# A change to a kernel

A Trainium2 kernel in raw Bass. Each change is traced through the code before it is run; then its result is given, and at the end why.

## The inputs

From the reference program:

~~~python
D_MODEL = 2048
BATCH = 1
SEQ = 256
DEPTH = 2
N_MIXERS = 2
N_S5 = (DEPTH + 1) // 2
N_DSA = DEPTH // 2
S5_GROUP = 16
S5_GROUPS = D_MODEL // S5_GROUP
S5_STATE = 64
DT_MIN = 0.001
DT_MAX = 0.1
N_HEADS = 16
HEAD_DIM = D_MODEL // N_HEADS
IDX_HEADS = 16
IDX_DIM = 64
TOPK_MAX = 256
Q_BLOCK = 128
ROPE_THETA = 10000.0
DSA_IN = 3 * D_MODEL + IDX_HEADS * IDX_DIM + IDX_HEADS + IDX_DIM
D_FF = ((8 * D_MODEL // 3 + 255) // 256) * 256
ALPHA = (2.0 * DEPTH) ** 0.25
BETA = (8.0 * DEPTH) ** -0.25
LN_EPS = 1e-5
kernel_name = "hybrid_s5_dsa_deepnorm_adaln"
_drawn_inputs = setup_inputs
def setup_inputs(seed: int = 0) -> dict:
    key = jax.random.key(seed)
    ks = jax.random.split(key, 24)
    f32 = jnp.float32
    D = D_MODEL
    def nrm(k, shape, scale):
        return jax.random.normal(k, shape, f32) * scale
    x = nrm(ks[0], (BATCH, SEQ, D), 1.0)
    c = nrm(ks[1], (BATCH, D), 1.0)
    positions = (jax.random.randint(ks[2], (BATCH, 1), 0, 4096) + jnp.arange(SEQ)[None, :]).astype(jnp.int32)
    ada_w = nrm(ks[3], (DEPTH, D, 6 * D), 0.1 * D ** -0.5)
    ada_b = nrm(ks[4], (DEPTH, 6 * D), 0.01)
    ln_g = 1.0 + nrm(ks[5], (DEPTH, 2, D), 0.02)
    ln_b = nrm(ks[6], (DEPTH, 2, D), 0.02)
    s5_in_w = nrm(ks[7], (N_S5, D, D), D ** -0.5)
    n_idx = jnp.arange(S5_STATE, dtype=f32)
    s5_a_re = -0.5 * jnp.exp(nrm(ks[8], (N_S5, S5_GROUPS, S5_STATE), 0.05))
    s5_a_im = math.pi * n_idx + nrm(ks[9], (N_S5, S5_GROUPS, S5_STATE), 0.05)
    s5_log_dt = jax.random.uniform(ks[10], (N_S5, S5_GROUPS), f32, math.log(DT_MIN), math.log(DT_MAX))
    s5_b_re = nrm(ks[11], (N_S5, S5_GROUPS, S5_STATE, S5_GROUP), (2 * S5_GROUP) ** -0.5)
    s5_b_im = nrm(ks[12], (N_S5, S5_GROUPS, S5_STATE, S5_GROUP), (2 * S5_GROUP) ** -0.5)
    s5_c_re = nrm(ks[13], (N_S5, S5_GROUPS, S5_GROUP, S5_STATE), S5_STATE ** -0.5)
    s5_c_im = nrm(ks[14], (N_S5, S5_GROUPS, S5_GROUP, S5_STATE), S5_STATE ** -0.5)
    s5_d = nrm(ks[15], (N_S5, D), 1.0)
    s5_glu_w = nrm(ks[16], (N_S5, D, 2 * D), D ** -0.5)
    s5_glu_w = s5_glu_w.at[:, :, :D].multiply(BETA)
    s5_glu_b = nrm(ks[17], (N_S5, 2 * D), 0.01)
    dsa_in_w = nrm(ks[18], (N_DSA, D, DSA_IN), D ** -0.5)
    dsa_out_w = nrm(ks[19], (N_DSA, D, D), BETA * D ** -0.5)
    ffn_w_in = nrm(ks[20], (DEPTH, D, 2 * D_FF), D ** -0.5)
    ffn_w_out = nrm(ks[21], (DEPTH, D_FF, D), BETA * D_FF ** -0.5)
    return {"x": x, "c": c, "positions": positions, "ada_w": ada_w, "ada_b": ada_b,
            "ln_g": ln_g, "ln_b": ln_b, "s5_in_w": s5_in_w, "s5_a_re": s5_a_re, "s5_a_im": s5_a_im,
            "s5_log_dt": s5_log_dt, "s5_b_re": s5_b_re, "s5_b_im": s5_b_im, "s5_c_re": s5_c_re,
            "s5_c_im": s5_c_im, "s5_d": s5_d, "s5_glu_w": s5_glu_w, "s5_glu_b": s5_glu_b,
            "dsa_in_w": dsa_in_w, "dsa_out_w": dsa_out_w, "ffn_w_in": ffn_w_in, "ffn_w_out": ffn_w_out}
def setup_inputs(seed=0):
    import zlib
    import numpy as np
    out = dict(_drawn_inputs(seed))
    spreads = {}
    factors = {'ada_b': 4.95,
     's5_a_re': 64.0,
     's5_a_im': 36.584,
     's5_log_dt': 37.856,
     's5_b_re': 48.496,
     's5_b_im': 51.208,
     's5_c_re': 49.584,
     's5_c_im': 49.576,
     's5_glu_b': 8.0}
    for name, (base, spread) in spreads.items():
        noise = np.random.default_rng([zlib.crc32(name.encode()), seed]).standard_normal(out[name].shape)
        drawn = base * np.exp(spread * noise) if base else spread * noise
        out[name] = __import__('jax').numpy.asarray(drawn.astype(out[name].dtype))
    for name, factor in factors.items():
        out[name] = (out[name] * factor).astype(out[name].dtype)
    return out
~~~

## The kernel

This version passes the check below. Parts that the changes do not touch are left out, as marked.

~~~python
from contextlib import ExitStack
import numpy as np
import concourse.bass as bass
from concourse import mybir
F32 = mybir.dt.float32
F32R = mybir.dt.float32r
I32 = mybir.dt.int32
ALU = mybir.AluOpType
ACT = mybir.ActivationFunctionType
AXX = mybir.AxisListType.X
ds = bass.ds
P = 128
SEQ = 256
TOK = SEQ // P
D = 2048
# ... lines 16 to 29 left out
NB = 512
UK = 2
RING = 4
CW = 1024
HALVES = D // CW
AW = 512
AU = D // P
VUNITS = HALVES * AU
FRONT = 2 * VUNITS
# ... lines 39 to 45 stand in the diff
          (6 * G, 1, 5 * D, 1, None)]
CHUNKS = SEQ // 2
HALF = CHUNKS // 2
LEAD = 16
PAIRS = GROUPS // 2
TWO_PI = 6.283185307179586
C1 = 6.28125
C2 = float(np.float32(int((TWO_PI - C1) * 2 ** 21) / 2 ** 21))
# ... lines 54 to 60 left out
    for at, dim in ((0, HD), (HD // 2, IDX_DIM)):
# ... lines 62 to 68 left out
def build(nc, x, c, positions, ada_w, ada_b, ln_g, ln_b, s5_in_w, s5_a_re, s5_a_im, s5_log_dt, s5_b_re, s5_b_im,
          s5_c_re, s5_c_im, s5_d, s5_glu_w, s5_glu_b, dsa_in_w, dsa_out_w, ffn_w_in, ffn_w_out, consts, out):
    ctx = ExitStack()
    with ctx:
        K = 1024
# ... lines 74 to 78 left out
        for name, size in (("xz", 16 * K), ("aT_hi", 16 * K), ("aT_lo", 16 * K), ("w_raw", 16 * K), ("w_hi", 16 * K),
                           ("w_lo", 16 * K), ("hT_hi", 16 * K), ("hT_lo", 16 * K), ("growA", 8 * K), ("growB", 8 * K),
                           ("ada_raw", 16 * K), ("ada_acc", 4 * K), ("brow", 4 * K), ("lnrow", 8 * K), ("stgA", 4 * K),
                           ("stgB", 4 * K), ("uT", 16 * K), ("ident", 512), ("ones", 512), ("parT", 512),
                           ("sin", 768), ("cos", 768), ("modcol", 768), ("phase", 3 * K), ("small", 768)):
            region(name, size)
        base = (nc.sbuf_base + 31) // 32 * 32
        ctx.enter_context(nc.sbuf_tensor("slab", [P, top[0] // 4], F32))
        def at(name, where, shape, dtype=F32, plus=0):
            return nc.alloc_sbuf_tensor_at(name, shape, dtype, offset=base + MAP[where] + plus)
# ... lines 89 to 93 left out
        w_raw = at("w_raw", "w_raw", [P, RING, UK, NB])
        w_hi = at("w_hi", "w_hi", [P, RING, UK, NB], F32R)
        w_lo = at("w_lo", "w_lo", [P, RING, UK, NB], F32R)
        w_hi_more = at("w_hi_more", "uT", [P, RING, UK, NB], F32R)
        w_lo_more = at("w_lo_more", "ada_raw", [P, RING, UK, NB], F32R)
        last_row = at("last_row", "hT_hi", [P, 4, 2, NB])
        grow = at("grow", "growA", [P, 2 * D])
        ada_raw = at("ada_raw", "ada_raw", [P, ARING, AW])
# ... lines 102 to 107 stand in the diff
        lnrow = at("lnrow", "lnrow", [P, 2, 2, NB])
        glub = at("glub", "lnrow", [P, 2, NB])
        stg = [at("stgA", "stgA", [P, TOK, NB]), at("stgB", "stgB", [P, TOK, NB])]
        ident = at("ident", "ident", [P, P])
        ones = at("ones", "ones", [P, P])
        parT = at("parT", "parT", [P, P])
        sin_t = at("sin_t", "sin", [P, 192])
# ... lines 115 to 117 left out
        dcol = at("dcol", "small", [P, KT], plus=64)
        scol = at("scol", "small", [P, KT], plus=128)
        bcol = at("bcol", "small", [P, KT], plus=192)
        stats = at("stats", "small", [P, TOK, 4, 6], plus=256)
        mv = at("mv", "small", [P, TOK, 2], plus=448)
        rstd = at("rstd", "small", [P, TOK, 2], plus=480)
        wic = at("wic", "small", [P, TOK, IDX_HEADS], plus=512)
        soft = at("soft", "small", [P, 4, 4], plus=640)
        uT = at("uT", "uT", [P, KT, SEQ])
        st = at("st", "w_hi", [P, CHUNKS, 2, 4, 2, 8])
        Btab = [[at(f"B{d}_{ri}_tab", w, [P, KT, P], plus=ri * 8 * K) for ri in range(2)] for d, w in ((0, "aT_hi"), (1, "aT_lo"))]
        Ctab = [[at(f"C{d}_{ri}_tab", "growB", [P, KT, P], plus=(2 * d + ri) * 8 * K) for ri in range(2)] for d in range(2)]
        K0 = at("K0", "lnrow", [P, KT, P])
        prod = at("prod", "phase", [P, 2, 2, 4, 2, 8])
        tmp = at("tmp", "phase", [P, 2, 4, 2, 8], plus=1024)
        square = at("square", "phase", [P, 3, PAIRS])
        lam1 = at("lam1", "phase", [P, 2, PAIRS], plus=1536)
        lam4 = at("lam4", "phase", [P, 2, 2, 4, 2, 8], plus=2048)
        Bnat = [at("Bnat_re", "w_hi", [P, STATE, GSIZE]), at("Bnat_im", "w_hi", [P, STATE, GSIZE], plus=4 * K)]
        Cnat = [at("Cnat_re", "w_hi", [P, KT, STATE], plus=8 * K), at("Cnat_im", "w_hi", [P, KT, STATE], plus=12 * K)]
        Bbar = [at("Bbar_re", "w_lo", [P, GSIZE, 2, STATE]), at("Bbar_im", "w_lo", [P, GSIZE, 2, STATE], plus=8 * K)]
        Btmp = [at("Btmp0", "aT_hi", [P, STATE, GSIZE]), at("Btmp1", "aT_hi", [P, STATE, GSIZE], plus=4 * K)]
        Bdiag = [at("Bdiag_re", "hT_hi", [P, PAIRS, 2, GSIZE]), at("Bdiag_im", "hT_hi", [P, PAIRS, 2, GSIZE], plus=8 * K)]
        Cmask = [at("Cmask_re", "hT_lo", [P, KT, 2, STATE]), at("Cmask_im", "hT_lo", [P, KT, 2, STATE], plus=8 * K)]
        BLdiag = [at("BLdiag_re", "w_lo", [P, PAIRS, 2, GSIZE]), at("BLdiag_im", "w_lo", [P, PAIRS, 2, GSIZE], plus=8 * K)]
        wide_tmp = [at("wide_tmp0", "w_hi", [P, PAIRS, 2 * GSIZE]), at("wide_tmp1", "w_hi", [P, PAIRS, 2 * GSIZE], plus=8 * K)]
        scratch = [0]
        def pre(name, shape, dtype=F32):
            t = at(name, "uT", shape, dtype, plus=scratch[0])
# ... lines 147 to 157 left out
        staged = [at(f"staged{n}", "uT", [P, 4, SEQ], plus=scratch[0] + n * 4 * K) for n in range(2)]
# ... lines 159 to 177 left out
        assert scratch[0] <= 16 * K
# ... lines 179 to 181 left out
        kiT = at("kiT", "phase", [P, SEQ], plus=2048)
# ... lines 183 to 185 left out
        score = at("score", "hT_hi", [P, 2, SEQ], plus=2 * K)
        relu = at("relu", "hT_hi", [P, 2, SEQ], plus=4 * K)
        off = at("off", "hT_hi", [P, TOK, SEQ], plus=6 * K)
        best = at("best", "hT_hi", [P, 8], plus=8 * K)
        logit = at("logit", "stgA", [P, 2, SEQ])
        prob = at("prob", "stgA", [P, 2, SEQ], plus=2 * K)
        probT = at("probT", "stgB", [P, 2, SEQ])
        PS = [ctx.enter_context(nc.psum_tensor("psA", [P, TOK, NB], F32)),
              ctx.enter_context(nc.psum_tensor("psB", [P, TOK, NB], F32))]
        T = ctx.enter_context(nc.psum_tensor("psT", [P, 2, NB], F32))
        M = ctx.enter_context(nc.psum_tensor("psM", [P, 2, NB], F32))
        def sem(name):
            return ctx.enter_context(nc.semaphore(name))
        w_landed = [sem(f"w_landed{n}") for n in range(RING)]
        w_hi_ready, w_lo_ready, w_used = sem("w_hi_ready"), sem("w_lo_ready"), sem("w_used")
# ... lines 201 to 207 stand in the diff
        T_full, T_hi, T_free = sem("T_full"), sem("T_hi"), sem("T_free")
        rope_ready, rows_landed, row_used = sem("rope_ready"), [sem("rows_landed0"), sem("rows_landed1")], sem("row_used")
        glub_landed, sigmoid_done = sem("glub_landed"), sem("sigmoid_done")
        xn_ready, scale_ready, h_hi, h_ready = sem("xn_ready"), sem("scale_ready"), sem("h_hi"), sem("h_ready")
        var_ready, std_ready = sem("var_ready"), sem("std_ready")
        gained, half_full, last_landed = sem("gained"), sem("half_full"), sem("last_landed")
        dve = sem("dve")
        const_ready, constants = sem("const_ready"), sem("constants")
        x_landed, in_landed, b_landed, cm_landed = sem("x_landed"), sem("in_landed"), sem("b_landed"), sem("cm_landed")
        pe_prep, act_prep, dve_prep = sem("pe_prep"), sem("act_prep"), sem("dve_prep")
        bu_full, bu_read_act, bu_read_dve = sem("bu_full"), sem("bu_read_act"), sem("bu_read_dve")
        rec, y_full, y_read, gelu_done, g_hi, s5_done = (
            sem("rec"), sem("y_full"), sem("y_read"), sem("gelu_done"), sem("g_hi"), sem("s5_done"))
        gbias_landed, gate_ready, gate_full, gate_done = sem("gbias_landed"), sem("gate_ready"), sem("gate_full"), sem("gate_done")
        idx_full, idx_relu, idx_read, sel_ready = sem("idx_full"), sem("idx_relu"), sem("idx_read"), sem("sel_ready")
        lg_full, lg_ready, exp_done, p_ready, pT_full, pT_ready, o_full, o_hi, o_ready = (
            sem("lg_full"), sem("lg_ready"), sem("exp_done"), sem("p_ready"), sem("pT_full"), sem("pT_ready"),
            sem("o_full"), sem("o_hi"), sem("o_ready"))
        out_ready, out_landed = sem("out_ready"), sem("out_landed")
# ... lines 227 to 237 left out
        glu = Run("glu", 4, s5_glu_w[0], (D, 0), ada=[(0, 3, 0)], before="s5")
        runs = [s5_in, glu]
# ... lines 240 to 258 left out
        unit = turn = hs = aT_parts = norms = 0
        roped = 1
        use = [0, 0]
        for r in runs:
# ... lines 263 to 269 left out
            r.unit, r.turn, r.use, r.roped, r.aT0 = unit, turn, list(use), roped, aT_parts
            unit += r.per * r.n
# ... lines 272 to 278 left out
        UNITS, TURNS, NORMS = unit, turn, norms
        AHEAD = RING - 1
        def splits_last(r):
            return r is runs[-1] or runs[runs.index(r) + 1].before == "ln"
        def split(r, i, s):
            return (s == 1 and i == r.n - 1 and splits_last(r)) or (s == 0 and i == 0 and r.before == "ln")
        def next_of(r):
            return None if r is runs[-1] else runs[runs.index(r) + 1]
        slots, tenants, held = [], [], [-1] * (2 * RING)
        for r in runs:
            for i in range(r.n):
                for n in range(r.per):
                    slot = min(range(2 * RING if split(r, i, n // r.units) else RING), key=lambda k: (held[k], -k))
                    slots.append(slot)
                    tenants.append(held[slot])
                    held[slot] = len(slots) - 1
        def high(u):
            return w_hi[:, slots[u]] if slots[u] < RING else w_hi_more[:, slots[u] - RING]
        def low(u):
            return w_lo[:, slots[u]] if slots[u] < RING else w_lo_more[:, slots[u] - RING]
        def ready_at(sent, place, most, end):
            upto = sent
            while upto < end and upto < sent + most and tenants[upto] < place:
                upto += 1
            return range(sent, upto)
        def filled_to(r):
            return r.unit + r.n * r.per if r is s5_in or splits_last(r) else UNITS
# ... lines 306 to 309 left out
        def not_gates(q):
            return sum(streamed(k)[3] is None for k in range(q))
        def ada_at(n, per):
            return [k for k in range(AU) if 1 + k * (per - 5) // AU == n]
        def col_place(a):
            if a < FRONT:
                half, n = divmod(a, VUNITS)
                return n % 2, n // 2, half
            v, n = divmod(a, VUNITS)
            k, half = divmod(n, HALVES)
            return v, k, half
# ... lines 321 to 331 stand in the diff
        def glu_after(n):
            return max(a for a in range(COLS) if col_slots[a] == n) + 1
        def input_bank(n, g):
            return (T, M)[g // 2][:, g % 2] if n % 2 else PS[g // 2][:, g % 2]
        def inputs_read(n):
            return (2 * n, 2 * n) if n <= 4 else (8 + 4 * (n - 4), 8)
        def rec_after(half, c):
            n = c - 1 + LEAD * half
            if n < LEAD:
                return 3 * n + 3
            if n < CHUNKS - 1:
                return 3 * LEAD + 6 * (n - LEAD) + 5 + half
            return 3 * LEAD + 6 * (CHUNKS - 1 - LEAD) + 3 * (n - CHUNKS + 2)
# ... lines 345 to 353 left out
        def closes(r):
            return r is runs[-1] or bool(runs[runs.index(r) + 1].before)
        def product(r, i, s):
            if r is s5_in and i + s == 0:
                return r.unit + crossed.index((r.units - 1, 0)) + 1
            return r.unit + i * r.per + (s + 1) * r.units
# ... lines 360 to 363 left out
        def _(sp):
            sp.dma_start(cst[:], consts).then_inc(in_landed, 16)
            sp.dma_start(cdn[0:KT], c.rearrange("b (t p) -> (b t) p", p=P)).then_inc(in_landed, 16)
            sp.dma_start(cdn[KT:2 * KT], s5_d.rearrange("b (t p) -> (b t) p", p=P)).then_inc(in_landed, 16)
            sp.dma_start(parn[0:64], ln_g.rearrange("i j (t p) -> (i j t) p", p=P)).then_inc(in_landed, 16)
            sp.dma_start(parn[64:128], ln_b.rearrange("i j (t p) -> (i j t) p", p=P)).then_inc(in_landed, 16)
            sp.dma_start(a_re[:], s5_a_re[0]).then_inc(in_landed, 16)
            sp.dma_start(a_im[:], s5_a_im[0]).then_inc(in_landed, 16)
            sp.dma_start(ldt[:], s5_log_dt[0].rearrange("(g o) -> g o", o=1)).then_inc(in_landed, 16)
            for row, c0 in ((0, 0), (32, 3 * D)):
                for layer in range(DEPTH):
                    sp.dma_start(biasn[64 * layer + row:64 * layer + row + 32],
                                 ada_b[layer, c0:c0 + 2 * D].rearrange("(a p) -> a p", p=P)).then_inc(bias_landed, 16)
            sp.dma_start(pos_i[:], positions.rearrange("b (a p) -> p (b a)", p=P), allow_slow_non_contiguous=True).then_inc(in_landed, 16)
            def ada_unit(q, k):
                chunk0, layer, c0, _, _ = streamed(q)
                u = q * AU + k
                if u >= ARING:
                    sp.wait_ge(ada_used, u - ARING + 1)
                sp.dma_start(ada_raw[:, k % ARING],
                             ada_w[layer, k * P:(k + 1) * P, c0 + (q - chunk0) * AW:c0 + (q - chunk0 + 1) * AW]
                             ).then_inc(ada_landed[k % ARING], 16)
            def col_unit(a):
                v, k, half = col_place(a)
                c0 = (D, 0, 2 * D, 4 * D, 3 * D)[v] + half * CW
                if col_tenant(a) >= 0:
                    sp.wait_ge(col_used, col_tenant(a) + 1)
                sp.dma_start(col_tile(a), ada_w[0, k * P:(k + 1) * P, c0:c0 + CW]).then_inc(col_landed[col_slot(a)[0]], 16)
            def w_unit(r, i, n):
                s, k = divmod(n, r.units)
                if r is s5_in and i == 0:
                    k, s = crossed[n]
                row = r.row + k * UK * P
                col = r.col[s] + i * r.step
                slot = (r.unit + i * r.per + n) % RING
                sp.dma_start(w_raw[:, slot, :, 0:r.width],
                             r.w[row:row + UK * P, col:col + r.width].rearrange("(k p) n -> p k n", p=P)
                             ).then_inc(w_landed[slot], 16)
            sp.dma_start(Bnat[0][:], s5_b_re[0]).then_inc(b_landed, 16)
            sp.dma_start(Bnat[1][:], s5_b_im[0]).then_inc(b_landed, 16)
            for a in range(MIXED):
                col_unit(a)
                if a == 3:
                    for ri, src in ((0, s5_c_re), (1, s5_c_im)):
                        sp.dma_start(Cnat[ri][:], src[0].rearrange("(t g) q n -> (g q) t n", g=8)).then_inc(cm_landed, 16)
                if a == AU:
                    sp.dma_start(xz[:], x.rearrange("b (a p) d -> p (b a) d", p=P)).then_inc(x_landed, 16)
            for n in range(8):
                if n < RING:
                    sp.wait_ge(col_used, MIXED - CRING + n + 1)
                else:
                    sp.wait_ge(w_lo_ready, n - RING + 1)
                w_unit(s5_in, 0, n)
                for a in range(MIXED + sum(beside[:max(0, n - 1)]), MIXED + sum(beside[:n])):
                    col_unit(a)
            for r in runs:
# ... lines 420 to 430 stand in the diff
                            sp.wait_ge(w_lo_ready, u - RING + 2)
                        elif u >= 8 and not (r is glu and i == 0 and n == r.units):
                            sp.wait_ge(w_lo_ready, u - RING + 1)
                        if u >= 8:
                            w_unit(r, i, n)
                        if q is not None:
                            first = r is glu and i == 0
                            if first and n == RING:
                                sp.wait_ge(y_full, 4)
                            if i == 1 and n == 0 and r.before == "ln":
                                sp.wait_ge(w_used, product(r, 0, 0))
# ... lines 442 to 446 left out
            for n in range(4 * TOK):
                t, chunk = divmod(n, 4)
                sp.wait_ge(out_ready, n + 1)
                sp.dma_start(out.rearrange("b (a p) d -> p (b a) d", p=P)[:, t, chunk * NB:(chunk + 1) * NB],
                             xz[:, t, chunk * NB:(chunk + 1) * NB]).then_inc(out_landed, 16)
            sp.wait_ge(out_landed, 16 * 4 * TOK)
        @block.gpsimd
        def _(pool):
            nc.gpsimd.memset(ident[:], 0.0).then_inc(const_ready, 1)
            nc.gpsimd.memset(ones[:], 1.0).then_inc(constants, 1)
            pool.wait_ge(const_ready, 1)
            nc.gpsimd.affine_select(out=ident[:], in_=ident[:], compare_op=ALU.not_equal, fill=1.0, base=0,
# ... lines 459 to 461 left out
            def load_brow(q):
                chunk0, layer, c0, gate, _ = streamed(q)
                if gate is None:
# ... lines 465 to 468 left out
                pool.dma_start(brow[:], ada_b[layer:layer + 1, c0:c0 + AW].to_broadcast([P, AW])).then_inc(brow_landed, 16)
            def load_rows(norm, chunk):
                if 4 * norm + chunk >= 2:
                    pool.wait_ge(row_used, 4 * norm + chunk - 1)
                for which, src in ((0, ln_g), (1, ln_b)):
                    pool.dma_start(lnrow[:, chunk % 2, which],
                                   src[norm // 2, norm % 2:norm % 2 + 1, chunk * NB:(chunk + 1) * NB].to_broadcast([P, NB])
                                   ).then_inc(rows_landed[chunk % 2], 16)
            for r in runs:
                if r.before == "ln":
                    if r.norm == 0:
                        pool.wait_ge(ps_free[1], glu.use[1] + glu.n)
# ... lines 481 to 484 left out
                if r is glu:
                    pool.wait_ge(col_used, FRONT + 1)
                    for j in range(4):
                        pool.dma_start(gate_bias[32 * j:32 * j + 32], ada_b[0:1, 2 * D + j * NB:2 * D + (j + 1) * NB].to_broadcast([32, NB])
                                       ).then_inc(gbias_landed, 16)
                    pool.wait_ge(y_full, 4)
                if r is attn_out:
                    pool.wait_ge(w_used, r.unit)
# ... lines 493 to 498 left out
                for i in range(r.n):
                    q = chunk_of(r, i)
                    if r.kind == "glu":
                        pool.wait_ge(ps_free[1], r.use[1] + i)
                        for which, c0 in ((0, D), (1, 0)):
                            pool.dma_start(glub[:, which], s5_glu_b[0:1, c0 + i * NB:c0 + (i + 1) * NB].to_broadcast([P, NB])).then_inc(glub_landed, 16)
                    if q is not None:
                        load_brow(q)
            pool.wait_ge(w_used, runs[-1].unit)
# ... lines 508 to 513 left out
        def _(act):
            sent = [0]
            def hi_unit(u):
                act.wait_ge(w_landed[u % RING], (u // RING + 1) * 16)
                if tenants[u] >= 0:
                    act.wait_ge(w_used, tenants[u] + 1)
                elif slots[u] >= RING:
                    act.wait_ge(s5_done, 8)
                nc.scalar.activation(high(u), w_raw[:, u % RING], ACT.Copy).then_inc(w_hi_ready, 1)
                sent[0] = u + 1
# ... lines 524 to 531 left out
            nc.scalar.activation(csil[:], T[:, 0, 0:KT], ACT.Silu).then_inc(act_prep, 1)
            nc.scalar.activation(dcol[:], T[:, 0, KT:2 * KT], ACT.Copy)
            nc.scalar.activation(modcol[:], T[:, 0, 2 * P:3 * P], ACT.Copy).then_inc(bias_ready, 1)
            nc.scalar.activation(parT[:], T[:, 0, P:2 * P], ACT.Copy).then_inc(act_prep, 1)
# ... lines 536 to 538 left out
            def table(n):
# ... lines 540 to 542 left out
                nc.scalar.activation(tab[:, 4 * j:4 * j + 4, :], PS[n % 2][:, n // 2 % 2].rearrange("p (j m) -> p j m", m=P),
                                     ACT.Copy).then_inc(act_prep, 1)
            def read_row(half):
                act.wait_ge(col_used, (half + 1) * VUNITS)
                nc.scalar.activation(front_row[:, half], M[:, 0], ACT.Copy).then_inc(rows_read, 1)
# ... lines 548 to 557 left out
            def h_high(g):
                act.wait_ge(T_free, s5_in.hturn + g + 1)
                nc.scalar.activation(hT_hi[:, 4 * g:4 * g + 4], staged[g % 2][:], ACT.Copy).then_inc(h_hi, 1)
# ... lines 561 to 573 left out
            def half_h(r, t, g):
# ... lines 575 to 580 left out
                for j in range(4):
                    k = 4 * g + j
                    ins = nc.scalar.activation(h32[:, j], T[:, g % 2, j * P:(j + 1) * P], ACT.Identity,
# ... lines 584 to 586 left out
                nc.scalar.activation(hT_hi[:, 4 * g:4 * g + 4, t * P:(t + 1) * P], h32, ACT.Copy).then_inc(h_hi, 1)
            def across(r):
                new = next_of(r)
                finish(r, r.n - 1, 0)
                end = r.unit + r.n * r.per
                hi_to(end - r.units, r.units, end)
                if new is None:
# ... lines 594 to 596 left out
                u = new.unit
                hi_unit(u)
                std(new.norm, 0)
                hi_unit(u + 1)
                half_h(new, 0, 0)
                hi_unit(u + 2)
                half_h(new, 0, 1)
                hi_unit(u + 3)
                half_h(new, 0, 2)
                hi_unit(u + 4)
                half_h(new, 0, 3)
                hi_unit(u + 5)
                std(new.norm, 1)
                hi_unit(u + 6)
                half_h(new, 1, 0)
                hi_unit(u + 7)
                for g in range(1, 4):
                    half_h(new, 1, g)
                hi_to(u + new.units - 1, AHEAD, UNITS)
            def read_T(r, i, k, dst, hi=False):
                act.wait_ge(T_full, r.turn + i * r.turns + (k + 1))
                n = dst.shape[1] if len(dst.shape) > 2 else 1
                src = T[:].rearrange("p a (b t) -> p (a b) t", t=SEQ)
                src = src[:, 0:n] if len(dst.shape) > 2 else src[:, 0]
                ins = nc.scalar.activation(dst, src, ACT.Copy)
                ins.then_inc(T_hi if hi else T_free, 1)
            def gelu(n):
                act.wait_ge(y_read, n + 1)
                part = (uT[:, 8:16, 0:P], uT[:, 0:8, :], uT[:, 8:16, P:2 * P])[n]
                nc.scalar.activation(part, part, ACT.Gelu_apprx_tanh).then_inc(gelu_done, 1)
            def g_high(k):
                act.wait_ge(gelu_done, 2 + k // 4)
                nc.scalar.activation(hT_hi[:, 2 * k:2 * k + 2], uT[:, 2 * k:2 * k + 2], ACT.Copy).then_inc(g_hi, 1)
            def s5():
                act.wait_ge(w_used, glu.unit)
                for n in range(8):
                    act.wait_ge(bu_full, n + 1)
# ... lines 634 to 652 stand in the diff
                for k in range(4, 8):
                    g_high(k)
            def attention():
                n = 0
                for t in range(TOK):
                    for h in range(IDX_HEADS):
                        act.wait_ge(idx_full, n + 1)
                        if n >= 2:
                            act.wait_ge(idx_read, n - 1)
                        else:
                            act.wait_ge(w_used, attn_out.unit)
                        nc.scalar.activation(relu[:, n % 2, 0:(t + 1) * P], PS[h % 2][:, h // 2 % 2, 0:(t + 1) * P],
                                             ACT.Relu, scale=IDX_DIM ** -0.5).then_inc(idx_relu, 1)
                        n += 1
                for a in range(TOK * HEADS + 2):
# ... lines 668 to 674 left out
                    if 1 <= a <= TOK * HEADS:
# ... lines 676 to 678 left out
                        nc.scalar.activation(probT[:, b % 2, 0:N], T[:, b % 2, 0:N], ACT.Copy).then_inc(pT_ready, 1)
                    if a >= 5 and a % 4 == 1:
# ... lines 681 to 683 left out
                        nc.scalar.activation(hT_hi[:, h:h + 4, t * P:(t + 1) * P],
                                             M[:, g % 2].rearrange("p (h t) -> p h t", t=P), ACT.Copy).then_inc(o_hi, 1)
            def finish(r, i, s):
                if r.kind in ("u", "v") or (r.kind == "ff" and s == 0):
                    act.wait_ge(w_used, product(r, i, s))
                if r.kind == "u":
                    nc.scalar.activation(stg[s][:], PS[s][:], ACT.Copy).then_inc(ps_free[s], 1)
                if r.kind == "ff" and s == 0:
                    act.wait_ge(ps_free[1], r.use[1] + i)
                    nc.scalar.activation(stg[0][:], PS[0][:], ACT.Silu).then_inc(ps_free[0], 1)
                if r.kind == "glu" and s == 0:
                    act.wait_ge(ps_free[0], r.use[0] + i + 1)
                    nc.scalar.activation(stg[0][:], stg[0][:], ACT.Sigmoid).then_inc(sigmoid_done, 1)
                if r.kind == "v":
                    nc.scalar.activation(v[:, :, cols(i, s)], PS[s][:], ACT.Copy).then_inc(ps_free[s], 1)
# ... lines 699 to 751 left out
        def _(vec):
# ... lines 753 to 759 left out
            def lo_unit(u):
                vec.wait_ge(w_hi_ready, u + 1)
                V.tensor_tensor(low(u), w_raw[:, u % RING], high(u).bitcast(F32), ALU.subtract).then_inc(w_lo_ready, 1)
                sent[0] = u + 1
# ... lines 764 to 909 left out
            def masked(n):
                vec.wait_ge(pe_prep, 28 + n)
                V.tensor_tensor(K0[:, 4 * n:4 * n + 4], PS[n % 2][:, n // 2 % 2].rearrange("p (j m) -> p j m", m=P),
                                cst[:, 98:98 + P].unsqueeze(1).to_broadcast([P, 4, P]), ALU.mult).then_inc(dve_prep, 1)
# ... lines 914 to 948 left out
                ins = V.tensor_tensor(stg[1][:, t], PS[1][:, t], other, ALU.add if r.kind == "glu" else ALU.mult)
# ... lines 950 to 959 left out
            def gated(i):
                vec.wait_ge(sigmoid_done, i + 1)
                vec.wait_ge(gate_done, 4)
# ... lines 963 to 975 left out
            def across(r):
# ... lines 977 to 1018 left out
                lo_to(u + new.units - 1, AHEAD, UNITS)
            def affine(norm, chunk, scale):
                vec.wait_ge(rows_landed[chunk % 2], 32 * (2 * norm + chunk // 2 + 1))
                part = xz[:, :, chunk * NB:(chunk + 1) * NB]
                gain, bias = (lnrow[:, chunk % 2, w].unsqueeze(1).to_broadcast([P, TOK, NB]) for w in range(2))
# ... lines 1024 to 1028 left out
            def states(slot):
                halves = [h for h in range(2) if 1 <= slot + 1 - LEAD * h < CHUNKS]
                for h in halves:
                    c = slot + 1 - LEAD * h
                    if c > 1:
                        vec.wait_ge(rec, rec_after(h, c - 1))
                    state = st[:, c - 1, h].rearrange("p g r f -> p (g r f)").unsqueeze(1).to_broadcast([P, 2, PAIRS])
                    V.tensor_tensor(prod[:, :, h].rearrange("p w g r f -> p w (g r f)"), state,
                                    lam4[:, :, h].rearrange("p w g r f -> p w (g r f)"), ALU.mult).then_inc(rec, 1)
                for h in halves:
                    c = slot + 1 - LEAD * h
                    vec.wait_ge(rec, rec_after(h, c) - 2 * len(halves))
                    V.tensor_tensor(tmp[:, h], prod[:, :, h, :, 0].rearrange("p w g f -> p g w f"),
                                    prod[:, :, h, :, 1].rearrange("p w g f -> p g w f"), ALU.add).then_inc(rec, 1)
                for h in halves:
                    c = slot + 1 - LEAD * h
                    vec.wait_ge(rec, rec_after(h, c) - len(halves))
                    state = st[:, c, h].rearrange("p g r f -> p (g r f)")
                    V.tensor_tensor(state, tmp[:, h].rearrange("p g w f -> p (g w f)"), state, ALU.add).then_inc(rec, 1)
            def skip(n):
                vec.wait_ge(y_full, (1, 3, 4)[n])
                for f in range(0 if n == 1 else 8, 8 if n == 1 else 16):
                    if n == 1:
                        src, tok = PS[f // 4][:, f // 2 % 2, f % 2 * SEQ:(f % 2 + 1) * SEQ], slice(0, SEQ)
                    else:
                        src, tok = T[:, f // 4 % 2, f % 4 * P:(f % 4 + 1) * P], slice(n // 2 * P, (n // 2 + 1) * P)
# ... lines 1055 to 1057 left out
                ins.then_inc(y_read, 1)
# ... lines 1059 to 1062 left out
            def s5():
# ... lines 1064 to 1070 left out
                for slot in range(CHUNKS - 1 + LEAD):
                    if slot == LEAD:
                        vec.wait_ge(bu_read_act, 24)
                    states(slot)
                    if slot == 66:
                        vec.wait_ge(col_used, 3 * VUNITS)
                        vec.wait_ge(gbias_landed, 64)
                        V.scalar_tensor_tensor(out=gate_row[:], in0=M[:, 0], scalar=1.0, in1=gate_bias[:], op0=ALU.add, op1=ALU.add
                                               ).then_inc(gate_ready, 1)
# ... lines 1080 to 1089 stand in the diff
            def rope(r, i, s, heads, half, table):
                vec.wait_ge(w_used, product(r, i, s))
                vec.wait_ge(T_full, r.turn + i * r.turns + (s - 1 if s else -1) if r.kind != "ki" else r.turn)
                vec.wait_ge(rope_ready, r.roped + i * r.blocks + s)
                c0 = IDX_HEADS if r.kind == "ki" else 0
                wide = heads * 2 * half
                for t in range(TOK):
                    at0 = t * half + (0 if table == "h" else 2 * (HD // 2))
                    shape = [P, heads, 2, half]
                    cosb, sinb = (w[:, at0:at0 + half].unsqueeze(1).unsqueeze(1).to_broadcast(shape) for w in (cos_t, sin_t))
                    src = PS[s][:, t, c0:c0 + wide].rearrange("p (h x d) -> p h x d", x=2, d=half)
# ... lines 1101 to 1111 left out
            def attention():
# ... lines 1113 to 1145 left out
                for a in range(A + 1):
                    if a < A:
# ... lines 1148 to 1152 left out
                        link(V.scalar_tensor_tensor(out=logit[:, a % 2, 0:N], in0=PS[a % 2][:, a // 2 % 2, 0:N], scalar=HD ** -0.5,
# ... lines 1154 to 1166 left out
            def finish(r, i, s):
                full = r.use[s] + i + 1
                if r.kind == "z":
# ... lines 1170 to 1173 left out
                    V.tensor_tensor(stg[s][:], PS[s][:], g, ALU.mult).then_inc(ps_free[s], 1)
# ... lines 1175 to 1194 left out
                if r.kind == "ff" and s == 1:
                    vec.wait_ge(ps_free[0], r.use[0] + i + 1)
                    vec.wait_ge(w_used, product(r, i, 1))
                    V.tensor_tensor(stg[1][:], stg[0][:], PS[1][:], ALU.mult).then_inc(ps_free[1], 1)
# ... lines 1199 to 1263 left out
        def _(pe):
            MM = nc.tensor.matmul
# ... lines 1266 to 1287 left out
            def col_units(first, end):
                for a in range(first, end, HALVES):
                    v, k, _ = col_place(a)
                    if a < FRONT:
                        if a == VUNITS:
                            pe.wait_ge(rows_read, 1)
                        for w in range(2):
                            pe.wait_ge(col_landed[col_slot(a + w)[0]], col_slot(a + w)[1])
                        for w in range(2):
                            for b in range(2):
                                row = 32 * (2 * w + b)
                                ins = MM(M[row:row + 32, 0], csil[:, k:k + 1].to_broadcast([P, 32]),
                                         col_tile(a + w)[:, b * NB:(b + 1) * NB], start=k == 0, stop=k == AU - 1)
                            ins.then_inc(col_used, 1)
                        continue
                    if v == 2 and k == 0:
                        pe.wait_ge(bu_read_act, inputs_read(8)[0])
                    if v == 4 and k == 0:
                        pe.wait_ge(gate_ready, 1)
                    for half in range(HALVES):
                        pe.wait_ge(col_landed[col_slot(a + half)[0]], col_slot(a + half)[1])
                    for half in range(HALVES):
                        for b in range(2):
                            row = 32 * (2 * half + b)
                            ins = MM(M[row:row + 32, v % 2], csil[:, k:k + 1].to_broadcast([P, 32]),
                                     col_tile(a + half)[:, b * NB:(b + 1) * NB], start=k == 0, stop=k == AU - 1)
                        ins.then_inc(col_used, 1)
# ... lines 1315 to 1332 left out
            nc.tensor.transpose(T[:, 0, P:2 * P], parn[:], ident[:]).then_inc(pe_prep, 1)
# ... lines 1334 to 1336 left out
            nc.tensor.transpose(T[:, 1, 0:P], lam_twice[0][:].rearrange("p a n -> p (a n)"), ident[:]).then_inc(pe_prep, 1)
            nc.tensor.transpose(T[:, 1, P:2 * P], lam_twice[1][:].rearrange("p a n -> p (a n)"), ident[:]).then_inc(pe_prep, 1)
# ... lines 1339 to 1380 left out
            for n in range(16, 24):
                if n < 20:
                    col_units(8 + 2 * n, 10 + 2 * n)
                table(n)
            def crossing():
                pe.wait_ge(act_prep, 29)
                for n in range(s5_in.per):
                    k, s = crossed[n]
                    if 0 < n < 8:
                        col_units(MIXED + sum(beside[:n - 1]), MIXED + sum(beside[:n]))
# ... lines 1391 to 1402 left out
            def inputs(n):
# ... lines 1404 to 1410 left out
                for f2 in range(2):
                    f = 2 * n + f2
                    for ri in range(2):
                        for d in range(2):
                            for g in range(4):
                                rows, c0 = slice(32 * g, 32 * g + 32), (2 * f2 + ri) * CHUNKS
                                ins = MM(input_bank(n, g)[:, c0 + d:c0 + CHUNKS], Btab[d][ri][rows, f, :],
# ... lines 1418 to 1420 left out
            def outputs(n, between):
                half, c0 = ((1, 0), (0, 0), (0, HALF), (1, HALF))[n]
                def place(f, d):
                    if half:
                        return T[:, f // 4 % 2, (f % 4 * 2 + d) * HALF:(f % 4 * 2 + d + 1) * HALF]
                    return PS[f // 4][:, f // 2 % 2, (f % 2 * 2 + d) * CHUNKS + c0:(f % 2 * 2 + d) * CHUNKS + c0 + HALF]
                per = 4 if half else 2
                for f in range(8 * half, 8 * half + 8):
                    MM(place(f, 1), K0[:, f], uT[:, f, 2 * c0 + 1:2 * (c0 + HALF):2], start=n != 2 and f % per == 0, stop=False)
                pe.wait_ge(rec, rec_after(half, c0 + HALF - 1))
                for f in range(8 * half, 8 * half + 8):
                    for d in range(2):
                        for ri in range(2):
                            for g in range(4):
                                rows = slice(32 * g, 32 * g + 32)
                                ins = MM(place(f, d)[rows], Ctab[d][ri][:, f, rows], st[:, c0:c0 + HALF, half, g, ri, f % 8],
                                         start=False, stop=n != 1 and f % per == per - 1 and d + ri == 2)
                    if f % 2:
                        col_units(between, between + 2)
                        between += 2
                ins.then_inc(y_full, 1)
# ... lines 1442 to 1460 stand in the diff
                pe.wait_ge(T_free, attn_out.turn)
                pe.wait_ge(ps_free[0], attn_out.use[0])
                pe.wait_ge(ps_free[1], attn_out.use[1])
                for t in range(TOK):
                    N = (t + 1) * P
                    for h in range(IDX_HEADS):
                        if n >= 4:
                            pe.wait_ge(idx_relu, n - 3)
                        rows = slice(64 * (h % 2), 64 * (h % 2) + 64)
                        MM(PS[h % 2][:, h // 2 % 2, 0:N], qiT[rows, h // 2, t * P:(t + 1) * P], kiT[rows, 0:N],
# ... lines 1471 to 1475 left out
                def logits(a):
# ... lines 1477 to 1480 left out
                    MM(PS[a % 2][:, a // 2 % 2, 0:N], qkT[:, h, t * P:(t + 1) * P], qkT[:, HEADS + h, 0:N],
# ... lines 1482 to 1484 left out
                for a in range(A + 2):
                    if a + 2 < A:
                        logits(a + 2)
                    if 1 <= a <= A:
# ... lines 1489 to 1492 left out
                        for k in range(b // HEADS + 1):
                            ins = nc.tensor.transpose(T[:, b % 2, k * P:(k + 1) * P], prob[:, b % 2, k * P:(k + 1) * P], ident[:])
                        ins.then_inc(pT_full, 1)
                    if a >= 2:
# ... lines 1497 to 1501 left out
                        for k in range(t + 1):
                            ins = MM(M[:, b // 4 % 2, b % 4 * P:(b % 4 + 1) * P], v[:, k, h * P:(h + 1) * P],
# ... lines 1504 to 1506 left out
            def turn(r, i, s):
# ... lines 1508 to 1512 left out
                if r.kind == "ki":
                    pe.wait_ge(rope_ready, r.roped + 1)
                    pe.wait_ge(T_free, r.turn)
                    for t in range(TOK):
                        ins = nc.tensor.transpose(T[:, 0, t * P:(t + 1) * P], stg[0][:, t, 0:P], ident[:])
                    ins.then_inc(T_full, 1)
            def operands(r, i, s, k, t=None):
                if r.kind == "z" and r.before is None:
                    pe.wait_ge(T_free, ff_turn + k // 2 + 1)
                    return aT_hi, aT_lo
                if r.kind == "glu":
# ... lines 1524 to 1528 left out
                elif r.before == "ln":
                    pe.wait_ge(h_ready, r.h0 + 4 * (TOK - 1 if t is None else t) + k // 2 + 1)
# ... lines 1531 to 1539 left out
            def across(r):
# ... lines 1541 to 1557 left out
                for t in range(TOK):
                    for k in range(new.units):
# ... lines 1560 to 1565 left out
                        if t == 0:
                            pe.wait_ge(w_lo_ready, new.unit + k + 1)
# ... lines 1568 to 1626 left out
~~~

## The check

Each version is built for the chip and then run in the instruction-level simulator with its race detector on. The run must end, and the outputs must be finite and agree with the reference within bounds. A version can fail by a data race, a semaphore race, a deadlock, NaN or inf, wrong values, a read of memory that it has not written, or a refusal by the build. The simulator fills memory that was never written with NaN and refuses most reads of bytes that still belong to an earlier tile. The race detector takes semaphore waits and drains, with what follows from them, as order. Queue order serves between TensorE's matmuls and transposes, except in the row-tile case below; on another engine it does not order a compute instruction's write after an earlier compute instruction's read, whatever the distance. It also counts as data races, when nothing orders them, two engines on one PSUM bank and 32-partition quadrant, reads included; two matmuls from different row tiles of one tiling mode into one bank and quadrant; and two Pool instructions in which different Q7 cores both read or both write the same 16 partitions, the cores being counted from each operand's start partition. A wait on an engine's compute instruction covers its earlier compute instructions. Most reads of SBUF or PSUM bytes last written under another tensor's name are refused, padding included.

## Change 1, to the kernel above

~~~diff
--- before.py
+++ after.py
@@ -39,7 +39,10 @@
 COLS = 5 * VUNITS
 CRING = 8
 MIXED = FRONT - AU
-GROW_UNITS = 56
+GROW_UNITS = 72
+STATE_UNITS = 80
+STATE_SLOTS = (11, 10, 9, 8, 13, 12, 6, 11, 10, 9, 8, 13, 12, 6, 2, 3)
+TILES = 14
 ARING = 8
 G = D // AW
 STREAM = [(0, 0, 5 * D, 1, None), (G, 1, 2 * D, 0, None), (2 * G, 1, 0, None, 4 * KT), (4 * G, 1, 3 * D, None, 6 * KT),
@@ -102,6 +105,7 @@
         ada_acc = at("ada_acc", "ada_acc", [P, AW])
         brow = at("brow", "brow", [P, AW])
         col_raw = [at("col_raw0", "w_raw", [P, 4, CW]), at("col_raw1", "growA", [P, 2, CW]), at("col_raw2", "stgA", [P, 2, CW])]
+        col_raw += [at("col_raw3", "w_lo", [P, 4, CW]), at("col_raw4", "w_hi", [P, 2, CW])]
         late_row = at("late_row", "stgB", [P, 2, NB])
         gate_row = at("gate_row", "stgB", [P, NB])
         gate_bias = at("gate_bias", "stgB", [P, NB], plus=2 * K)
@@ -201,7 +205,7 @@
         ada_landed = [sem(f"ada_landed{n}") for n in range(ARING)]
         ada_used, brow_landed, chunk_summed, chunk_stored = (sem("ada_used"), sem("brow_landed"), sem("chunk_summed"),
                                                           sem("chunk_stored"))
-        col_landed = [sem(f"col_landed{n}") for n in range(CRING)]
+        col_landed = [sem(f"col_landed{n}") for n in range(TILES)]
         rows_read, rows_turned, cols_added = sem("rows_read"), sem("rows_turned"), sem("cols_added")
         col_used, bias_landed, bias_ready = sem("col_used"), sem("bias_landed"), sem("bias_ready")
         ps_free = [sem("psA_free"), sem("psB_free")]
@@ -321,11 +325,14 @@
         col_slots = [a % CRING if a < MIXED else CRING // 2 + a % (CRING // 2) for a in range(FRONT)]
         beside = (4, 4, 4, 2, 2, 0, 0, 0)
         crossed = [(k, s) for k in range(6) for s in range(2)] + [(6, 0), (7, 0), (6, 1), (7, 1)]
-        col_slots += [m % 7 if m < GROW_UNITS else (0, 1, 2, 3, 6)[(m - GROW_UNITS) % 5] for m in range(COLS - FRONT)]
+        col_slots += [m % 7 if m < GROW_UNITS else (0, 1, 2, 3, 6)[(m - GROW_UNITS) % 5] for m in range(STATE_UNITS)]
+        col_slots += STATE_SLOTS
         def col_slot(a):
             return col_slots[a], 16 * col_slots[:a + 1].count(col_slots[a])
         def col_tile(a):
             n = col_slot(a)[0]
+            if n >= CRING:
+                return col_raw[3][:, n - 8] if n < 12 else col_raw[4][:, n - 12]
             return col_raw[0][:, n] if n < RING else col_raw[n // 2 - 1][:, n % 2]
         def col_tenant(a):
             return max((b for b in range(a) if col_slots[b] == col_slots[a]), default=-1)
@@ -420,11 +427,20 @@
                 if r is glu:
                     sp.wait_ge(w_lo_ready, glu.unit)
                     for a in range(FRONT, COLS):
+                        if a == FRONT + STATE_UNITS:
+                            sp.wait_ge(y_full, 2)
+                            sp.wait_ge(rec, rec_after(1, HALF + 1))
+                        if a == COLS - 8:
+                            for n in range(2):
+                                sp.wait_ge(col_used, glu_after(n))
+                                w_unit(glu, 0, n)
                         col_unit(a)
                 for i in range(r.n):
                     q = chunk_of(r, i)
                     for n in range(r.per):
                         u = r.unit + i * r.per + n
+                        if r is glu and i == 0 and n < 2:
+                            continue
                         if r is glu and i == 0 and n < RING:
                             sp.wait_ge(col_used, glu_after(n))
                         elif r is glu and i == 0 and n == r.units - 1:
@@ -634,19 +650,21 @@
                     for g in range(2 if n < 4 else 4):
                         out_, in_ = states_of(n, g)
                         nc.scalar.activation(out_, in_, ACT.Copy).then_inc(bu_read_act, 1)
+                gelu(0)
                 act.wait_ge(col_used, FRONT + GROW_UNITS)
                 for j in range(4):
                     act.wait_ge(gate_full, j + 1)
-                    nc.scalar.activation(grow[:, j * NB:(j + 1) * NB], PS[j // 2][:, j % 2], ACT.Copy).then_inc(gate_done, 1)
-                gelu(0)
+                    nc.scalar.activation(grow[:, j * NB:(j + 1) * NB], T[:, j % 2], ACT.Copy).then_inc(gate_done, 1)
                 act.wait_ge(col_used, 4 * VUNITS)
                 nc.scalar.activation(late_row[:, 0], M[:, 1], ACT.Copy).then_inc(rows_read, 1)
                 gelu(1)
-                for n in range(AHEAD):
+                for n in range(2):
                     hi_unit(glu.unit + n)
                 act.wait_ge(y_full, 4)
                 for k in range(4):
                     g_high(k)
+                act.wait_ge(col_used, glu_after(13))
+                hi_unit(glu.unit + 2)
                 gelu(2)
                 act.wait_ge(col_used, 5 * VUNITS)
                 nc.scalar.activation(late_row[:, 1], M[:, 0], ACT.Copy).then_inc(rows_read, 1)
@@ -1080,10 +1098,13 @@
                     if slot == 108:
                         skip(0)
                 skip(1)
-                for n in range(AHEAD):
+                for n in range(2):
+                    vec.wait_ge(col_used, glu_after(11 - n))
                     lo_unit(glu.unit + n)
                 g_low(0)
                 g_low(1)
+                vec.wait_ge(col_used, glu_after(9))
+                lo_unit(glu.unit + 2)
                 skip(2)
                 for k in range(2, 8):
                     g_low(k)
@@ -1442,19 +1463,20 @@
             def s5():
                 for n in range(8):
                     inputs(n)
-                col_units(FRONT, FRONT + 44)
+                col_units(FRONT, FRONT + 56)
+                outputs(0, FRONT + 56)
+                outputs(1, FRONT + 64)
+                pe.wait_ge(y_read, 1)
                 pe.wait_ge(gate_ready, 1)
                 for j in range(4):
-                    ins = MM(PS[j // 2][:, j % 2], ident[:, 32 * j:32 * j + 1].to_broadcast([P, P]), gate_row[:], start=True, stop=True)
-                    ins.then_inc(gate_full, 1)
-                col_units(FRONT + 44, FRONT + 56)
-                outputs(0, FRONT + 56)
-                pe.wait_ge(gate_done, 4)
-                outputs(1, FRONT + 64)
+                    if j == 2:
+                        pe.wait_ge(gate_done, 2)
+                    MM(T[:, j % 2], ident[:, 32 * j:32 * j + 1].to_broadcast([P, P]), gate_row[:], start=True, stop=True
+                       ).then_inc(gate_full, 1)
                 col_units(FRONT + 72, FRONT + 76)
                 outputs(2, FRONT + 76)
                 col_units(FRONT + 84, FRONT + 88)
-                pe.wait_ge(y_read, 1)
+                pe.wait_ge(gate_done, 4)
                 outputs(3, FRONT + 88)
             def attention():
                 n = 0
~~~

### Trace

1. Hunks in order.
- Constants: `GROW_UNITS` 56→72, `STATE_UNITS` 80, 16 `STATE_SLOTS`, `TILES` 14.
- New tiles: `col_raw3` at w_lo (4 tiles of 4 KiB) and `col_raw4` at w_hi (2 tiles).
- `col_landed` grows to 14 semaphores.
- `col_slots` and `col_tile` are extended.
- SP: waits on `y_full` 2 and `rec` before unit FRONT+80. `w_unit(glu, 0, 0..1)` is issued at a = COLS-8, with a `continue` for n < 2.
- ACT: `gelu(0)` is moved up, gate copies read T, and the third high unit comes later.
- DVE: the low units wait on `col_used`, and the third comes later.
- PE: gate matmuls go to T after `outputs(1)`.

2. Sizes. VUNITS = 2·16 = 32, FRONT = 64, COLS = 160. COLS-FRONT = 96 = 80+16, so every unit has a slot. With m = a-64:
- m 72..79 take 0,1,2,3,6,0,1,2.
- m 80..95 take 11,10,9,8,13,12,6,11,10,9,8,13,12,6,2,3.

The largest slot is 13 and there are 14 semaphores. Tiles 8..11 give `col_raw3[:, 0..3]`, and 12..13 give `col_raw4[:, 0..1]`. The indices fit.

3. PE coverage: m 0..55, 56..63 in `outputs(0)`, 64..71 in `outputs(1)`, 72..75, 76..83 in `outputs(2)`, 84..87, 88..95 in `outputs(3)`. Each unit occurs once and in order, so `col_used` keeps its meaning.

4. Do the new tiles overwrite live state? `st` is 128 chunks of 512 bytes, 64 KiB from w_hi on. w_hi holds chunks 0..31, w_lo 32..63, hT_hi 64..95 and hT_lo 96..127. Tiles 12, 13 cover chunks 0..15, and tiles 8..11 cover 32..63. PE reads of chunks 0..63 are `outputs(0)` and `outputs(1)`, finished at `y_full` 2. The last DVE read there is the product for c = 64 in half 1, reading chunk 63. SP waits for `rec_after(1, 65)`: n = 80, 48+384+6 = 438, the end of state 65. Half 0 is 16 chunks ahead. `outputs(2)` and `outputs(3)` read only chunks 64..127, so no foreign-name read arises. ACT's copies into `st` precede this through `bu_read_act` 24, which PE waits for at a = 64. This closes.

5. Reuse of one tile and its semaphore: m 87 (tile 11) waits for the use of m 80, m 88 for 81, m 91 for 84, m 92 for 85, m 93 (tile 6) for 86, m 94 (tile 2) for 79, m 95 (tile 3) for 75. `sp.wait_ge(col_used, col_tenant(a) + 1)` orders each, so two DMAs never share a semaphore in flight.

6. Slots 4, 5 lie in growA, which the gate copies overwrite (j·NB up to 2048 floats, 8 KiB). Their last units are m 67 and 68. ACT waits for `col_used` FRONT+72, which is beyond both. `Ctab` starts at growB and is untouched.

7. Gate matmuls in T. `outputs(0)` has half = 1, so its result sits in T. `skip(0)` reads it and increments `y_read` to 1, and PE waits for that before the gates. j = 0 writes bank 0 and j = 1 bank 1. `gate_done` 2 precedes j = 2 and 3, so no bank is written while ACT reads it. `outputs(3)`, which writes T again, waits for `gate_done` 4, and its start flags at f = 8 and 12 clear both banks. `skip(2)` waits for `y_full` 4. `gate_row` is not overwritten by `late_row[:, 0]` until ACT has seen `gate_full` 4.

8. Removed waits. `gate_ready` and `gate_done` no longer stand before `outputs(0)`/`outputs(1)`. Does PE write PS over unread inputs? `col_units` at v = 2 waits for `bu_read_act` 24. DVE's reads are also covered by the `rec` wait of `outputs(0)`, which precedes every PS write of `outputs(1)`. Does the K0 product in `outputs(0)` lose its order after `masked`? K0 is written in preparation, while PE uses s5_in low units up to unit 31 before the inputs. The printed lines put `masked` in the table preparation, though its call lies in left-out lines, so this rests on DVE order there. M bank 0 is restarted at a = 128, where `gate_ready` is still awaited.

9. Weights of glu. The slot rule takes the largest index first, and s5_in has 32 units, so units 32, 33, 34, 35 take slots 3, 2, 1, 0. Raw slots are 0, 1, 2, 3.
- Raw 0, 1: last tile uses m 77, 78. SP waits 142, 143 and then loads.
- Raw 2, 3: waits 159, 160.
- High slots 3, 2 are chunks 16..31, outside `col_raw4`. ACT is past `y_read` 2, hence past `y_full` 3.
- High slot 1 is tile 13, last m 91; ACT waits 156.
- Low slots 3, 2, 1 are tiles 11, 10, 9; DVE waits 152, 153, 154, matching m 87, 88, 89.
- Unit 35 uses high slot 0 (tile 12) and low slot 0 (tile 8). Its raw load follows `col_used` 160, so `w_landed` carries the order.

10. Does `continue` drop ada units at n = 1? `ada_at(1, 16)` gives k = 0, 1, but `if first and n == RING: sp.wait_ge(y_full, 4)` stands because `Ctab` covers ada_raw. The issuing lines are left out; the printed ones point to none before n = 4 for this turn.

11. Cycle search.
- PE reaches `y_full` 2 needing only m < 72; SP issues through m 76 freely once earlier tiles are used. m 77 needs m 72 used, after the gates.
- The gates need `y_read` 1. DVE slot 108 needs `y_full` 1, and `outputs(0)` needs state 63 of half 1, slot 78. Slot 66 needs `col_used` 96.
- ACT's `gelu(0)` needs the same `y_read` 1, then serves the gates; before that, PE is held on ACT only for work that ACT issues ahead of `gelu(0)`, such as the copies into `st`.
- `outputs(2)` needs slot 126 and m 76..83, all issued. SP at m 88 waits for 142 and 143, both inside `outputs(2)`.
- DVE waits for 152 and 153; `outputs(3)` needs `gate_done` 4, `rec` and m 88..95.
- `g_low(0..1)` need `g_high`, which needs `y_full` 4. ACT's third high unit needs 156 and the raw load after 159, and DVE's third low unit needs only that. `skip(2)` then frees `gelu(2)`, behind the third high unit on ACT. No loop exists.

12. `g_high` writes chunks 64..95 after `y_full` 4, and `g_low` writes 96..127 after `g_hi`. M bank 1 is read by ACT at `col_used` 128 while PE writes M bank 0; per the Trainium skill's PSUM page, different banks do not collide.

13. Weighing: no fault follows from the printed lines. The riskiest access is the column DMA into w_lo over `st` chunks 32..63, closed by `sp.wait_ge(rec, rec_after(1, HALF + 1))` with `y_full` 2. Residual risk lies in the left-out ada lines and the call to `masked`. A pass is forecast.

Verdict before the run: it passes the check (chance of passing: 86 in 100).

### Result

The version passed the check. It also gave the right result on a Trainium2 chip.

## Why change 1 passed

A near version failed with a data race:

~~~text
RaceCondition: Single-core race (core 0)
WRITE(w_hi_55) without proper synchronization with prior op READ(col_raw4_68) which is PE instruction #1588, but this WRITE is only synchronized with PE instructions through #1581.
Prior Instruction I-14107 :  PE Matmult out=[dt.float32@psM_set+65536:[[1024, 32], [1, 512]]] in=[dt.float32@col_raw4_68_set+1024:[[2048, 128], [1, 512]], dt.float32@csil_82_set+10:[[16, 128], [0, 32]]] start_tensor_calc=False stop_tensor_calc=False tile_size=(128, 32) tile_position=(0, 64) 
[cut]
~~~

From that version to this one:

~~~diff
--- before.py
+++ after.py
@@ -42,5 +42,5 @@
 GROW_UNITS = 72
 STATE_UNITS = 80
-STATE_SLOTS = (8, 9, 10, 11, 12, 13, 6, 8, 9, 10, 11, 12, 13, 6, 12, 13)
+STATE_SLOTS = (11, 10, 9, 8, 13, 12, 6, 11, 10, 9, 8, 13, 12, 6, 2, 3)
 TILES = 14
 ARING = 8
@@ -106,5 +106,5 @@
         brow = at("brow", "brow", [P, AW])
         col_raw = [at("col_raw0", "w_raw", [P, 4, CW]), at("col_raw1", "growA", [P, 2, CW]), at("col_raw2", "stgA", [P, 2, CW])]
-        col_raw += [at("col_raw3", "w_lo", [P, 4, CW]), at("col_raw4", "w_hi", [P, 2, CW], plus=8 * K)]
+        col_raw += [at("col_raw3", "w_lo", [P, 4, CW]), at("col_raw4", "w_hi", [P, 2, CW])]
         late_row = at("late_row", "stgB", [P, 2, NB])
         gate_row = at("gate_row", "stgB", [P, NB])
@@ -297,5 +297,4 @@
                     tenants.append(held[slot])
                     held[slot] = len(slots) - 1
-        print([(i,slots[glu.unit+i],tenants[glu.unit+i]) for i in range(8)], glu.unit)
         def high(u):
             return w_hi[:, slots[u]] if slots[u] < RING else w_hi_more[:, slots[u] - RING]
@@ -665,5 +664,5 @@
                 for k in range(4):
                     g_high(k)
-                act.wait_ge(col_used, glu_after(12))
+                act.wait_ge(col_used, glu_after(13))
                 hi_unit(glu.unit + 2)
                 gelu(2)
@@ -1101,9 +1100,9 @@
                 skip(1)
                 for n in range(2):
-                    vec.wait_ge(col_used, glu_after(8 + n))
+                    vec.wait_ge(col_used, glu_after(11 - n))
                     lo_unit(glu.unit + n)
                 g_low(0)
                 g_low(1)
-                vec.wait_ge(col_used, glu_after(10))
+                vec.wait_ge(col_used, glu_after(9))
                 lo_unit(glu.unit + 2)
                 skip(2)
~~~

The easiest place to break was the overlap of the borrowed column tiles with glu's first high weights. By the printed slot rule, glu's first three units take slots 3, 2, 1. `for n in range(2): hi_unit(glu.unit + n)` has no wait for the new tiles' last reads. It is safe because `at("col_raw4", "w_hi", [P, 2, CW])` puts tiles 12 and 13 on high slots 0 and 1. The third unit, in slot 1, follows `act.wait_ge(col_used, glu_after(13))`, value 156. The fourth, in slot 0, has its raw load behind `col_used` 160.

The near version added `plus=8 * K`, which put tiles 12 and 13 on high slots 2 and 3. Its message names a `col_raw4` read at element 1024, `csil` column 10 and column group 64: tile 13, k = 10, half 1, b = 0. With v = 4 that is m = 85, and the near slot list gives m = 85 slot 13. ACT's `WRITE(w_hi_55)` was ordered only through PE #1581, before that read, #1588. The written unit is likely glu's first, in slot 3. The deciding rule, from the check, is that a write over earlier-read bytes on another engine needs an ordering wait.

The trace in hindsight. The forecast was right. Step 9 decided it: high slots 3 and 2 lie "outside `col_raw4`", and the waits 156 and 152, 153, 154 recount correctly from m = 91, 87, 88, 89. Step 4's 438 also recounts. Step 8 rested on the left-out call to `masked`, and step 10 on left-out ada lines; step 9's count of 32 s5_in units also leans partly on left-out definitions. The pass settles, for the checker, the doubts about K0's order and about ada units skipped by `continue`. The correct result on the chip supports the values.

To carry over. When DMA tiles borrow a weight ring's memory, map each tile's bytes to the ring slots and list the order in which the allocator reuses them. Then check that every first write into a slot follows the last PE read of the tile under it.
